# Final row LayerNorm: centring moved to VectorE, scaling to ScalarE, with a one-row software pipeline

A Trainium2 kernel in raw Bass, reviewed for correctness before it was run.

## The reference

~~~python
import jax, jax.numpy as jnp
from jax import lax
import numpy as np
D_MODEL = 1024
BATCH = 1
SEQ = 1024
DEPTH = 1
HEAD_DIM = 64
N_Q_HEADS = D_MODEL // HEAD_DIM
N_KV_HEADS = N_Q_HEADS // 4
GQA_GROUP = N_Q_HEADS // N_KV_HEADS
ATTN_WIDTH = N_Q_HEADS * HEAD_DIM
KV_WIDTH = N_KV_HEADS * HEAD_DIM
WINDOW = 128
BLOCK = 128
CONV_WIDTH = D_MODEL
CONV_K = 3
D_FF = -(-8 * D_MODEL // (3 * 256)) * 256
SPLIT_SIZES = (ATTN_WIDTH, KV_WIDTH, KV_WIDTH, CONV_WIDTH, CONV_WIDTH, CONV_WIDTH, D_MODEL, D_MODEL)
IN_WIDTH = sum(SPLIT_SIZES)
SPLIT_POINTS = np.cumsum(SPLIT_SIZES)[:-1].tolist()
ALPHA = (2.0 * DEPTH) ** 0.25
BETA = (8.0 * DEPTH) ** -0.25
LN_EPS = 1e-5
NEG_INF = -1e30
kernel_name = "hybrid_shortconv_swa_sink_alibi_deepnorm"
def layer_norm(x, g, b):
    xf = x.astype(jnp.float32)
    mu = jnp.mean(xf, axis=-1, keepdims=True)
    var = jnp.mean(jnp.square(xf - mu), axis=-1, keepdims=True)
    y = (xf - mu) * lax.rsqrt(var + LN_EPS) * g.astype(jnp.float32) + b.astype(jnp.float32)
    return y.astype(x.dtype)
def alibi_slopes(n_heads):
    return np.array([2.0 ** (-8.0 * (i + 1) / n_heads) for i in range(n_heads)], dtype=np.float32)
def short_conv_mixer(b_gate, c_gate, h, conv_w):
    u = c_gate * h
    rhs = conv_w[:, None, :].astype(u.dtype)
    y = lax.conv_general_dilated(u, rhs, window_strides=(1,), padding=[(CONV_K - 1, 0)],
                                 dimension_numbers=('NWC', 'WIO', 'NWC'),
                                 feature_group_count=CONV_WIDTH)
    return b_gate * y
def sliding_window_attention(q, k, v, sinks):
    bsz, seq = q.shape[0], q.shape[1]
    nblk = seq // BLOCK
    qb = q.reshape(bsz, nblk, BLOCK, N_KV_HEADS, GQA_GROUP, HEAD_DIM)
    def band(t):
        tb = t.reshape(bsz, nblk, BLOCK, N_KV_HEADS, HEAD_DIM)
        prev = jnp.pad(tb[:, :-1], ((0, 0), (1, 0), (0, 0), (0, 0), (0, 0)))
        return jnp.concatenate([prev, tb], axis=2)
    kb, vb = band(k), band(v)
    scores = jnp.einsum('bnqkgd,bnskd->bnkgqs', qb, kb).astype(jnp.float32) * (HEAD_DIM ** -0.5)
    qi = np.arange(BLOCK)[:, None]
    kj = np.arange(2 * BLOCK)[None, :]
    dist = BLOCK + qi - kj
    in_window = (dist >= 0) & (dist < WINDOW)
    key_pos = (np.arange(nblk)[:, None] - 1) * BLOCK + np.arange(2 * BLOCK)[None, :]
    valid = in_window[None] & (key_pos >= 0)[:, None, :]
    slopes = alibi_slopes(N_Q_HEADS).reshape(N_KV_HEADS, GQA_GROUP)
    bias = -slopes[:, :, None, None] * np.abs(dist).astype(np.float32)[None, None]
    scores = jnp.where(valid[None, :, None, None], scores + bias, NEG_INF)
    sink = sinks.astype(jnp.float32).reshape(N_KV_HEADS, GQA_GROUP)[:, :, None, None]
    m = jnp.maximum(jnp.max(scores, axis=-1, keepdims=True), sink)
    p = jnp.exp(scores - m)
    probs = p / (jnp.sum(p, axis=-1, keepdims=True) + jnp.exp(sink - m))
    out = jnp.einsum('bnkgqs,bnskd->bnqkgd', probs.astype(v.dtype), vb)
    return out.reshape(bsz, seq, ATTN_WIDTH)
def setup_inputs(seed: int = 0) -> dict:
    key = jax.random.key(seed)
    ks = jax.random.split(key, 13)
    f32 = jnp.float32
    x = jax.random.normal(ks[0], (BATCH, SEQ, D_MODEL), f32)
    w_in = jax.random.normal(ks[1], (DEPTH, D_MODEL, IN_WIDTH), f32) * D_MODEL ** -0.5
    conv_w = jax.random.normal(ks[2], (DEPTH, CONV_K, CONV_WIDTH), f32) * CONV_K ** -0.5
    attn_sinks = jax.random.normal(ks[3], (DEPTH, N_Q_HEADS), f32) * 0.5
    w_out = jax.random.normal(ks[4], (DEPTH, D_MODEL, D_MODEL), f32) * (D_MODEL ** -0.5 * BETA)
    ln1_g = 1.0 + 0.02 * jax.random.normal(ks[5], (DEPTH, D_MODEL), f32)
    ln1_b = 0.02 * jax.random.normal(ks[6], (DEPTH, D_MODEL), f32)
    w_gate = jax.random.normal(ks[7], (DEPTH, D_MODEL, D_FF), f32) * D_MODEL ** -0.5
    w_up = jax.random.normal(ks[8], (DEPTH, D_MODEL, D_FF), f32) * D_MODEL ** -0.5
    w_down = jax.random.normal(ks[9], (DEPTH, D_FF, D_MODEL), f32) * (D_FF ** -0.5 * BETA)
    ln2_g = 1.0 + 0.02 * jax.random.normal(ks[10], (DEPTH, D_MODEL), f32)
    ln2_b = 0.02 * jax.random.normal(ks[11], (DEPTH, D_MODEL), f32)
    return {"x": x, "w_in": w_in, "conv_w": conv_w, "attn_sinks": attn_sinks, "w_out": w_out,
            "ln1_g": ln1_g, "ln1_b": ln1_b, "w_gate": w_gate, "w_up": w_up, "w_down": w_down,
            "ln2_g": ln2_g, "ln2_b": ln2_b}
def reference(x, w_in, conv_w, attn_sinks, w_out, ln1_g, ln1_b, w_gate, w_up, w_down, ln2_g, ln2_b):
    bsz, seq = x.shape[0], x.shape[1]
    for l in range(DEPTH):
        proj = jnp.einsum('bsd,de->bse', x, w_in[l])
        q, k, v, cb, cc, ch, g_conv, g_attn = jnp.split(proj, SPLIT_POINTS, axis=-1)
        y_conv = short_conv_mixer(cb, cc, ch, conv_w[l])
        y_attn = sliding_window_attention(q, k, v, attn_sinks[l])
        merged = jax.nn.sigmoid(g_conv) * y_conv + jax.nn.sigmoid(g_attn) * y_attn
        mix = jnp.einsum('bse,ed->bsd', merged, w_out[l])
        x = layer_norm(ALPHA * x + mix, ln1_g[l], ln1_b[l])
        hid = jax.nn.silu(jnp.einsum('bsd,df->bsf', x, w_gate[l])) * jnp.einsum('bsd,df->bsf', x, w_up[l])
        ffn = jnp.einsum('bsf,fd->bsd', hid, w_down[l])
        x = layer_norm(ALPHA * x + ffn, ln2_g[l], ln2_b[l])
    return x.reshape(bsz, seq, D_MODEL)
_drawn_inputs = setup_inputs
def setup_inputs(seed=0):
    import zlib
    import numpy as np
    out = dict(_drawn_inputs(seed))
    spreads = {}
    factors = {'attn_sinks': 7.906, 'ln2_g': 2.923, 'ln2_b': 2.83}
    for name, (base, spread) in spreads.items():
        noise = np.random.default_rng([zlib.crc32(name.encode()), seed]).standard_normal(out[name].shape)
        drawn = base * np.exp(spread * noise) if base else spread * noise
        out[name] = __import__('jax').numpy.asarray(drawn.astype(out[name].dtype))
    for name, factor in factors.items():
        out[name] = (out[name] * factor).astype(out[name].dtype)
    return out
~~~

## The kernel before

This version passed the check below.

Parts that the change does not touch are left out, as marked.

~~~python
from contextlib import ExitStack
import numpy as np
import concourse.bass as bass
from concourse import mybir
F32 = mybir.dt.float32
F32R = mybir.dt.float32r
ALU = mybir.AluOpType
ACT = mybir.ActivationFunctionType
AX_X = mybir.AxisListType.X
P = 128
D = 1024
S = 1024
DT = D // P
HALF = 512
HD = 64
NQ, NKV = 16, 4
G = NQ // NKV
NB = S // P
DFF = 2816
FT = DFF // P
NG = FT // 2
ALPHA = 2.0 ** 0.25
EPS = 1e-5
NEG = -1e30
SCALE = HD ** -0.5
COL_Q, COL_K, COL_V = 0, D, D + NKV * HD
COL_CB = COL_V + NKV * HD
COL_CC, COL_CH, COL_GC, COL_GA = (COL_CB + D * n for n in (1, 2, 3, 4))
PRO_TILES = 4
TILES = [("q", 0), ("q", 1), ("ga", 0), ("ga", 1)] + [(x, j) for j in (0, 1) for x in ("cc", "ch", "gc", "cb")]
PRO_UNITS = [(0, 0), (1, 0), (0, 1), (1, 1), (2, 0), (2, 1), (3, 0), (3, 1)]
NT = len(TILES)
IN_TILES = PRO_TILES + NKV * NT
OUT_TILES = 2 * DT
COLS = {"q": COL_Q, "ga": COL_GA, "cc": COL_CC, "ch": COL_CH, "cb": COL_CB, "gc": COL_GC}
# ... lines 36 to 48 left out
STEPS = head_schedule()
WARM = [26, 4, 4, 4, 0]
LAST = [("unit", 0), ("rows", 0), ("unit", 1), ("silu", 0), ("rows", 1), ("unit", 2), ("rows", 2), ("unit", 3),
        ("silu", 1)] + [("rows", i) for i in range(3, NB)]
SOFT = 8
def turned(n, kb):
    return 0 if n == 0 else 2 * n - 1 + kb
NTURN = 2 * NB - 1
def build(nc, x, w_in, conv_w, sinks, w_out, ln1_g, ln1_b, w_gate, w_up, w_down, ln2_g, ln2_b, out):
    ctx = ExitStack()
    with ctx:
        def sem(name):
            return ctx.enter_context(nc.semaphore(name))
        def sb(stack, name, shape, dt=F32):
            return stack.enter_context(nc.sbuf_tensor(name, shape, dt))
# ... lines 64 to 136 left out
        ps = ctx.enter_context(nc.psum_tensor("ps", [P, 8, HALF], F32))
        SCORE, TURN, OUT = 3, 5, 7
# ... lines 139 to 146 left out
        k_copied, v_copied, v_turned, v_kept = sem("k_copied"), sem("v_copied"), sem("v_turned"), sem("v_kept")
        prep_act, prep_dve = sem("head_prep_act"), sem("head_prep_dve")
        q_hi_s, q_lo_s = sem("q_hi_done"), sem("q_lo_done")
        ga_s, cc_s, gc_s = sem("ga_tanh_done"), sem("cc_copied"), sem("gc_tanh_done")
        conv_s = sem("conv_step")
        scores_s, soft_s, exp_s = sem("scores_done"), sem("softmax_step"), sem("exp_done")
        turn_s, pt_hi_s, pt_lo_s = sem("probs_turned"), sem("pt_hi_done"), sem("pt_lo_done")
        values_s, olo_s, o_s = sem("values_done"), sem("o_lo_copied"), sem("o_step")
        merge_s = sem("merge_done")
        m_hi_s, m_lo_s, xsum_s = sem("m_hi_done"), sem("m_lo_done"), sem("x_sum_done")
        out_s, res_s = sem("out_unit_done"), sem("res_tile_done")
        acc_s, cen_s, sq_s = sem("channel_sum_step"), sem("centred"), sem("squared")
        even_s, odd_s, stat_s = sem("even_squares_step"), sem("odd_squares_step"), sem("stat_done")
        std_s, inv_s, norm_s = sem("std_done"), sem("inverse_done"), sem("normalised")
        n_hi_s, n_lo_s, scaled_s = sem("norm_hi_done"), sem("norm_lo_done"), sem("residual_scaled")
        fw_in = [sem(f"ffn_w_landed{i}") for i in range(6)]
        fw_hi_s, fw_lo_s = sem("ffn_w_hi_done"), sem("ffn_w_lo_done")
        f_s, d_s = sem("gate_up_unit_done"), sem("down_unit_done")
        silu_s, hid_s, add_s = sem("silu_act_step"), sem("hidden_step"), sem("down_added")
        rows_in = sem("ln2_rows_in")
        ot_s, bn_s, std2_s, inv2_s = sem("rows_turned"), sem("row_stats_step"), sem("row_std_done"), sem("row_inverse_done")
        rcen_s, rgam_s, rout_s = sem("rows_centred"), sem("rows_scaled"), sem("rows_done")
        last_s = sem("last_half_row_done")
        stored = [sem(f"stored{i}") for i in range(4)]
        block = ctx.enter_context(nc.Block())
        def half(h):
            return slice(h * HALF, (h + 1) * HALF)
        def blk(n):
            return slice(n * P, (n + 1) * P)
        def fp(ap):
            return ap.bitcast(F32)
        def unit_bank(u):
            return u % 3
        def consumed(k, u):
            kind, j = TILES[u // 2]
            h = u % 2
            if kind == "q":
                return q_lo_s, 8 * k + 4 * j + 2 * h + 2
            if kind == "ga":
                return ga_s, 4 * k + 2 * j + h + 1
            if kind == "cc":
                return cc_s, 4 * k + 2 * j + h + 1
            if kind == "gc":
# ... lines 190 to 207 left out
        OB = 4
        MEAN, VAR, INV = 6, 7, 5
        ROW_BANKS = [4, 6, 4, 6, 0, 2, 4, 6]
        def row_out(i):
            return raw_b[:, i % 4].rearrange("p t c -> p (t c)") if i % 4 < 2 else raw_d[:, i % 4 - 2]
        def row_banks(i):
            return ps[:, ROW_BANKS[i]:ROW_BANKS[i] + 2, :]
        @block.sync
        def _(sp):
            def load_w(tile_slot, w, col):
                src = w[0, :, bass.ds(col, P)].rearrange("(t p) c -> p t c", p=P)
                sp.dma_start(raw[:, tile_slot], src).then_inc(w_in_s[tile_slot], 16)
            for i in range(NB):
                sp.dma_start(xs[:, i, :], x[0, blk(i), :]).then_inc(x_in[i], 16)
                if i in (0, 3):
                    load_w(i // 3, w_in, COL_V + P * (i // 3))
            with nc.allow_non_contiguous_dma(reason="per-channel parameters, loaded once"):
                sp.dma_start(snk[:], sinks[0:1, :].partition_broadcast(P)).then_inc(params_in, 16)
                for t in range(3):
                    sp.dma_start(cw[:, :, t], conv_w[0, t].rearrange("(m p) -> p m", p=P)).then_inc(params_in, 16)
                for dst, src in ((lng, ln1_g), (lnb, ln1_b)):
                    sp.dma_start(dst[:], src[0].rearrange("(m p) -> p m", p=P)).then_inc(params_in, 16)
            for t in (2, 3):
                sp.wait_ge(w_lo_s, t - 1)
                load_w(t % 2, w_in, COL_K + P * (t - 2))
            with sp.Fori(0, NKV) as k:
                for i, (kind, j) in enumerate(TILES):
                    sp.wait_ge(w_lo_s, k * NT + (PRO_TILES + i - 1))
                    load_w(i % 2, w_in, k * (2 * P) + (COLS[kind] + P * j))
            def load_ffn(g, s):
# ... lines 238 to 240 left out
                else:
                    src = w_down[0, bass.ds(g * (2 * P) + P * (s - 4), P), :]
                sp.dma_start(ffn_raw(s), src).then_inc(fw_in[s], 16)
            for v in range(OUT_TILES):
                sp.wait_ge(w_lo_s, IN_TILES + v - 1)
                load_w(v % 2, w_out, P * (v % DT))
                if v == DT:
                    sp.wait_ge(merge_s, 2 * NKV)
                    load_ffn(0, 0)
                    load_ffn(0, 1)
            for s in (2, 3):
                sp.wait_ge(w_lo_s, IN_TILES + OUT_TILES - 3 + s)
                load_ffn(0, s)
            sp.wait_ge(out_s, OUT_TILES)
            load_ffn(0, 4)
            load_ffn(0, 5)
            with sp.Fori(1, NG) as g:
                for s in range(6):
                    sp.wait_ge(fw_lo_s, g * 6 + (s - 5))
                    load_ffn(g, s)
            sp.wait_ge(scaled_s, 2 * DT)
            for n, row in enumerate((ln2_g, ln2_b)):
                sp.dma_start(ln2_rows[:, n, :], row[0:1, :].partition_broadcast(P)).then_inc(rows_in, 16)
            for i in range(NB - 1):
                sp.wait_ge(rout_s, i + 1)
                sp.dma_start(out[0, blk(i), :], row_out(i)).then_inc(stored[i % 4], 16)
            i = NB - 1
            for b, half_done in enumerate((rout_s, last_s)):
                sp.wait_ge(half_done, NB if b == 0 else 1)
                sp.dma_start(out[0, blk(i), half(b)], row_out(i)[:, half(b)]).then_inc(stored[i % 4], 16)
            for i in range(4):
                sp.wait_ge(stored[i], 16 * (NB // 4 + (i == 3)))
        @block.gpsimd
        def _(pool):
            pool.memset(ident[:], 0.0).then_inc(tables, 1)
            pool.wait_ge(tables, 1)
            pool.affine_select(out=ident[:], in_=ident[:], compare_op=ALU.not_equal, fill=1.0, base=0,
                               pattern=[[-1, P]], channel_multiplier=1).then_inc(tables, 1)
            pool.memset(mean_of[:], 1.0 / D).then_inc(tables, 1)
            pool.memset(eps[:], EPS).then_inc(tables, 1)
            pool.memset(u_pad[:, 0:2], 0.0).then_inc(tables, 1)
            pool.iota(negdist[:], pattern=[[1, 2 * P]], base=-P, channel_multiplier=-1,
                      allow_small_or_imprecise_dtypes=True).then_inc(tables, 1)
            pool.memset(mask[:], 0.0).then_inc(tables, 1)
            pool.wait_ge(tables, 7)
            pool.affine_select(out=mask[:], in_=mask[:], compare_op=ALU.is_ge, fill=NEG, base=P,
                               pattern=[[-1, 2 * P]], channel_multiplier=1).then_inc(tables, 1)
            pool.wait_ge(tables, 8)
            pool.affine_select(out=mask[:], in_=mask[:], compare_op=ALU.is_ge, fill=NEG, base=-1,
                               pattern=[[1, 2 * P]], channel_multiplier=-1).then_inc(tables, 1)
# ... lines 291 to 297 left out
            def merge(k, h):
                pool.wait_ge(conv_s, k * 24 + (23 + h))
                pool.wait_ge(o_s, k * (3 * NB) + (3 * NB // 2) * (h + 1))
                both = res[:, bass.ds(k * 2, 2), half(h)]
                pool.tensor_tensor(both, both, tga[:, :, half(h)], ALU.add).then_inc(merge_s, 1)
            with pool.Fori(0, NKV) as k:
                for i in range(NT):
# ... lines 305 to 311 left out
            def channel_sum(q, m):
# ... lines 313 to 319 left out
                else:
                    pool.wait_ge(acc_s, 7 * q + m - 1)
                pool.tensor_tensor(acc[:], first, res[:, m, half(q)], ALU.add).then_inc(acc_s, 1)
            def even_squares(q):
                for m in (2, 4, 6):
                    pool.wait_ge(sq_s, 8 * q + m + 1)
                    if m > 2:
                        pool.wait_ge(even_s, 3 * q + m // 2 - 1)
                    pool.tensor_tensor(sq_acc[:, 0], sq_acc[:, 0], sq[:, 0], ALU.add).then_inc(even_s, 1)
            def out_low_part(v):
                pool.wait_ge(w_hi_s, IN_TILES + v + 1)
# ... lines 331 to 338 left out
                out_low_part(v)
            ffn_low_part(0, 0)
            for v in range(3):
                channel_sum(1, v)
            out_low_part(14)
            channel_sum(1, 3)
            out_low_part(15)
            channel_sum(1, 4)
            ffn_low_part(0, 1)
            channel_sum(1, 5)
            ffn_low_part(0, 2)
            channel_sum(1, 6)
            channel_sum(1, 7)
            ffn_low_part(0, 3)
            even_squares(1)
            ffn_low_part(0, 4)
            ffn_low_part(0, 5)
            with pool.Fori(1, NG) as g:
                for s in range(6):
                    ffn_low_part(g, s)
            pool.wait_ge(rows_in, 32)
            for i in range(NB):
                cols = slice(0, HALF if i == NB - 1 else D)
                pool.wait_ge(rgam_s, i + 1)
                pool.tensor_tensor(row_out(i)[:, cols], row_out(i)[:, cols], ln2_rows[:, 1, cols],
                                   ALU.add).then_inc(rout_s, 1)
        @block.scalar
        def _(act):
            def high_part(landed, slot, free, count):
                act.wait_ge(w_in_s[slot], landed)
                if free is not None:
                    act.wait_ge(free, count)
                act.activation(w_hi[:, slot], raw[:, slot], ACT.Copy).then_inc(w_hi_s, 1)
            def x_high(i):
                act.wait_ge(x_turned, i + 1)
                st, cg = i // 2, i % 2
                act.activation(act_hi[:, 4 * cg:4 * cg + 4, blk(st)],
                               ps[:, 4 + i % 4, :].rearrange("p (c s) -> p c s", c=4), ACT.Copy).then_inc(x_hi_s, 1)
            for i in range(16):
                x_high(i)
                if i == 1:
                    high_part(16, 0, None, 0)
                if i == 7:
                    high_part(16, 1, None, 0)
            for n, (t, h) in enumerate(PRO_UNITS):
                act.wait_ge(unit_s, n + 1)
                bank = ps[:, unit_bank(n + 1), :]
                if t < 2:
                    if n >= 2:
                        act.wait_ge(v_turned, n - 1)
                    act.activation(yc[:, half(n % 2)], bank, ACT.Copy).then_inc(v_copied, 1)
                else:
                    j = t - 2
                    for e in range(2):
                        for to in range(2):
                            act.activation(res[to * HD:(to + 1) * HD, 2 * (2 * j + e), half(h)],
                                           bank[e * HD:(e + 1) * HD, :], ACT.Copy).then_inc(k_copied, 1)
                if (t, h) in ((0, 1), (1, 1), (2, 1)):
                    high_part(16 * ((t + 2) // 2 + 1), t % 2, unit_s, n + 1)
            act.wait_ge(v_kept, 8)
            act.wait_ge(k_copied, 16)
            with act.Fori(0, NKV) as k:
                high_part(k * (16 * NT // 2) + 16 * ((PRO_TILES + 1) // 2 + 1), 1, unit_s,
                          k * (2 * NT) + 2 * PRO_TILES)
                act.activation(ks_hi[:], res[:, bass.ds(k * 2, 1), :].rearrange("p a s -> p (a s)"), ACT.Copy).then_inc(prep_act, 1)
                act.activation(vs[:, :, 0:HD],
                               res[:, bass.ds(k * 2 + 1, 1), 0:NB * HD].rearrange("p a (b d) -> p (a b) d", b=NB),
                               ACT.Copy).then_inc(prep_act, 1)
                for step, n in STEPS:
                    if step == "unit":
# ... lines 409 to 414 left out
                        if kind == "q":
                            for e in range(2):
                                rows = slice(e * HD, (e + 1) * HD)
                                act.activation(q_st[rows, 2 * j + e, half(h)], bank[rows, :],
                                               ACT.Copy).then_inc(q_hi_s, 1)
                        elif kind == "ga":
                            act.activation(tga[:, j, half(h)], bank, ACT.Tanh, scale=0.5).then_inc(ga_s, 1)
                        elif kind == "cc":
                            if j:
                                act.wait_ge(conv_s, k * 24 + 12)
                            act.activation(ccs[:, half(h)], bank, ACT.Copy).then_inc(cc_s, 1)
                        elif kind == "gc":
                            if j:
                                act.wait_ge(conv_s, k * 24 + 10)
                            act.activation(tgc[:, half(h)], bank, ACT.Tanh, scale=0.5).then_inc(gc_s, 1)
                        if h == 1 and n < 2 * NT - 1:
                            i = n // 2
# ... lines 432 to 459 left out
            def ffn_high_part(g, s, free, count):
                act.wait_ge(fw_in[s], (g + 1) * 16)
                act.wait_ge(free, count)
                act.activation(ffn_hi(s), ffn_raw(s), ACT.Copy).then_inc(fw_hi_s, 1)
            def squares(q, ms=range(DT)):
                for m in ms:
# ... lines 466 to 470 left out
            def root(q):
                act.wait_ge(stat_s, 3 * q + 2)
                act.activation(std[:], ps[:, VAR, 0:4], ACT.Sqrt, bias=eps[:]).then_inc(std_s, 1)
            def norm_high(q, ms):
                for m in ms:
                    act.wait_ge(norm_s, 8 * q + m + 1)
                    act.activation(act_hi[:, m, half(q)], res[:, m, half(q)], ACT.Identity,
                                   bias=lnb[:, m:m + 1]).then_inc(n_hi_s, 1)
            def out_high_part(v):
                act.wait_ge(w_in_s[v % 2], 16 * ((IN_TILES + v) // 2 + 1))
                act.wait_ge(out_s, out_slot_free(v))
                act.activation(out_hi(v), raw[:, v % 2], ACT.Copy).then_inc(w_hi_s, 1)
            act.wait_ge(params_in, 16 * 6)
            out_high_part(2)
# ... lines 485 to 501 left out
            def silu(g, h, t):
                act.wait_ge(f_s, g * 8 + (4 * h + 2 * t + 1))
                if h:
                    act.wait_ge(hid_s, g * 12 + (3 * t + 1))
                act.activation(tanh_g[:, t], ps[:, 2 * t, :], ACT.Tanh, scale=0.5).then_inc(silu_s, 1)
                act.wait_ge(hid_s, g * 12 + (6 * h + 3 * t + 2))
                act.activation(hid_hi[:, t, half(h)], hid[:, t], ACT.Copy, scale=0.5).then_inc(silu_s, 1)
            squares(1)
            silu(0, 0, 0)
            root(1)
            norm_high(1, range(DT))
            silu(0, 0, 1)
            ffn_high_part(0, 4, out_s, OUT_TILES)
            ffn_high_part(0, 5, out_s, OUT_TILES)
            with act.Fori(0, NG - 1) as g:
                silu(g, 1, 0)
                silu(g, 1, 1)
                for s in range(4):
                    ffn_high_part(g + 1, s, f_s, g * 8 + 8)
                for s in (4, 5):
                    ffn_high_part(g + 1, s, d_s, g * 16 + 16)
                act.wait_ge(hid_s, g * 12 + 12)
                silu(g + 1, 0, 0)
                silu(g + 1, 0, 1)
            def row_centre(i):
                act.wait_ge(bn_s, 4 * i + 3)
                act.activation(std2[:, i % 2:i % 2 + 1], mv[:, i % 2, 1:2], ACT.Sqrt, bias=eps[:]).then_inc(std2_s, 1)
                act.wait_ge(bn_s, 4 * i + 4)
                if i >= 4:
                    act.wait_ge(stored[i % 4], 16 * (i // 4))
                for bs in ((0, 2),) if i < NB - 1 else ((0, 1), (1, 2)):
                    cols = slice(bs[0] * HALF, bs[1] * HALF)
                    act.activation(row_out(i)[:, cols].rearrange("p (b s) -> p b s", s=HALF),
                                   row_banks(i)[:, bs[0]:bs[1]], ACT.Identity,
                                   bias=neg_mean[:, i % 2:i % 2 + 1]).then_inc(rcen_s, 1)
            for step, n in LAST:
                if step == "silu":
                    silu(NG - 1, 1, n)
                elif step == "rows":
                    row_centre(n)
        @block.vector
        def _(dve):
            dve.wait_ge(tables, 13)
            for i in range(16):
                dve.wait_ge(x_hi_s, i + 1)
                st, cg = i // 2, i % 2
                dst = (slice(None), slice(4 * cg, 4 * cg + 4), blk(st))
                dve.tensor_tensor(act_lo[dst], ps[:, 4 + i % 4, :].rearrange("p (c s) -> p c s", c=4),
                                  fp(act_hi[dst]), ALU.subtract).then_inc(x_lo_s, 1)
            for i in range(4):
                j, h = PRO_UNITS[i]
                dve.wait_ge(v_turned, i + 1)
                src = ps[:, 3 + i % 2, :].rearrange("p (b e d) -> p e b d", b=4, e=2)
                for e in range(2):
                    dst = res[:, 2 * (2 * j + e) + 1, 4 * HD * h:4 * HD * (h + 1)].rearrange("p (b d) -> p b d", b=4)
                    dve.tensor_copy(dst, src[:, e]).then_inc(v_kept, 1)
            dve.wait_ge(params_in, 16 * 6)
            with dve.Fori(0, NKV) as k:
                def prep_done(n):
                    dve.wait_ge(prep_dve, k * 9 + n)
                dve.wait_ge(prep_act, k * 2 + 1)
# ... lines 563 to 568 left out
                for g in range(G):
                    dve.scalar_tensor_tensor(out=bias[:, g], in0=negdist[:], scalar=slope[:, g:g + 1], in1=mask[:],
                                             op0=ALU.mult, op1=ALU.add).then_inc(prep_dve, 1)
                prep_done(6)
                dve.tensor_scalar(slope[:], slope[:], 2.0 ** (-8.0 * G / NQ), None, ALU.mult).then_inc(prep_dve, 1)
                dve.tensor_copy(snkc[:], snk[:, bass.ds(k * G, G)]).then_inc(prep_dve, 1)
                dve.tensor_copy(cwc[:], cw[:, bass.ds(k * 2, 2), :]).then_inc(prep_dve, 1)
# ... lines 576 to 579 left out
                def unit(n):
# ... lines 581 to 585 left out
                    if kind == "q":
                        for e in range(2):
                            rows, other = slice(e * HD, (e + 1) * HD), slice((1 - e) * HD, (2 - e) * HD)
                            dve.wait_ge(q_hi_s, k * 8 + (4 * j + 2 * h + 2))
                            dve.tensor_tensor(q_st[other, 2 * j + e, cols], bank[rows, :],
                                              fp(q_st[rows, 2 * j + e, cols]), ALU.subtract).then_inc(q_lo_s, 1)
                    elif kind == "ch":
                        dve.wait_ge(unit_s, done)
                        dve.wait_ge(cc_s, k * 4 + (2 * j + h + 1))
                        conv_done(j, 4 * h)
                        dve.tensor_tensor(u_pad[:, 2 + h * HALF:2 + (h + 1) * HALF], bank, ccs[:, cols],
                                          ALU.mult).then_inc(conv_s, 1)
                        conv_done(j, 4 * h + 1)
                        dve.tensor_scalar(yc[:, cols], u_pad[:, h * HALF:(h + 1) * HALF], cwc[:, j, 0:1], None,
                                          ALU.mult).then_inc(conv_s, 1)
                        for t in (1, 2):
                            conv_done(j, 4 * h + 1 + t)
                            dve.scalar_tensor_tensor(out=yc[:, cols], in0=u_pad[:, h * HALF + t:(h + 1) * HALF + t],
                                                     scalar=cwc[:, j, t:t + 1], in1=yc[:, cols], op0=ALU.mult,
                                                     op1=ALU.add).then_inc(conv_s, 1)
                    elif kind == "gc":
                        dve.wait_ge(gc_s, k * 4 + (2 * j + h + 1))
                        conv_done(j, 8 + h)
                        dve.scalar_tensor_tensor(out=yc[:, cols], in0=tgc[:, cols], scalar=1.0, in1=yc[:, cols],
                                                 op0=ALU.add, op1=ALU.mult).then_inc(conv_s, 1)
                    elif kind == "cb":
                        dve.wait_ge(unit_s, done)
# ... lines 613 to 701 left out
            def normalise_half(q, ms):
                dve.wait_ge(stat_s, 3 * q + 3)
                dve.wait_ge(sq_s, 8 * q + 8)
                for m in ms:
                    tile = res[:, m, half(q)]
                    dve.scalar_tensor_tensor(out=tile, in0=tile, scalar=lng[:, m:m + 1], in1=ps[:, INV, :],
                                             op0=ALU.mult, op1=ALU.mult).then_inc(norm_s, 1)
                    if m > ms[0]:
                        norm_low(q, m - 1)
                norm_low(q, ms[-1])
            def scale_residual(q):
                dve.wait_ge(n_lo_s, 8 * q + 8)
                for m in range(DT):
                    dve.tensor_scalar(res[:, m, half(q)], res[:, m, half(q)], lnb[:, m:m + 1], ALPHA,
                                      ALU.add, ALU.mult).then_inc(scaled_s, 1)
            dve.memset(inv[:], 0.0).then_inc(res_s, OB)
            for m in range(DT):
                mixer_low(0, m)
            for v in range(OUT_TILES):
# ... lines 721 to 725 left out
                dve.scalar_tensor_tensor(out=res[:, m, half(h)], in0=res[:, m, half(h)], scalar=ALPHA,
                                         in1=ps[:, v % OB, :], op0=ALU.mult, op1=ALU.add).then_inc(res_s, 1)
                if h == 0:
                    mixer_low(1, m)
# ... lines 730 to 739 left out
            def hidden(g, h, t):
# ... lines 741 to 743 left out
                dve.scalar_tensor_tensor(out=hid[:, t], in0=tanh_g[:, t], scalar=1.0, in1=ps[:, 2 * t, :],
                                         op0=ALU.add, op1=ALU.mult).then_inc(hid_s, 1)
                dve.wait_ge(f_s, g * 8 + (4 * h + 2 * t + 2))
                dve.wait_ge(hid_s, g * 12 + (6 * h + 3 * t + 1))
                dve.tensor_tensor(hid[:, t], hid[:, t], ps[:, 2 * t + 1, :], ALU.mult).then_inc(hid_s, 1)
                dve.wait_ge(silu_s, g * 8 + (4 * h + 2 * t + 2))
                dve.scalar_tensor_tensor(out=hid_lo[:, t, half(h)], in0=hid[:, t], scalar=0.5,
# ... lines 751 to 753 left out
            centre(1)
            hidden(0, 0, 0)
            invert(1)
            normalise_half(1, range(DT))
            hidden(0, 0, 1)
            scale_residual(1)
            dve.wait_ge(scaled_s, 2 * DT)
            def add_down(g, v):
                h, m = v // DT, v % DT
                dve.wait_ge(d_s, g * 16 + (v + 1))
                dve.tensor_tensor(res[:, m, half(h)], res[:, m, half(h)], ps[:, 4 + v % 4, :],
                                  ALU.add).then_inc(add_s, 1)
            with dve.Fori(0, NG - 1) as g:
                hidden(g, 1, 0)
                hidden(g, 1, 1)
                for v in range(2 * DT):
                    add_down(g, v)
                dve.wait_ge(add_s, g * 16 + 16)
                dve.wait_ge(hid_s, g * 12 + 12)
                hidden(g + 1, 0, 0)
                hidden(g + 1, 0, 1)
            def row_stats(i):
                k = i % 2
                for b in range(2):
                    dve.wait_ge(ot_s, 2 * i + b + 1)
                    dve.bn_stats(bn[:, k, b], row_banks(i)[:, b]).then_inc(bn_s, 1)
                dve.wait_ge(bn_s, 4 * i + 2)
                dve.bn_aggr(mv[:, k], bn[:, k].rearrange("p b s -> p (b s)")).then_inc(bn_s, 1)
                dve.wait_ge(bn_s, 4 * i + 3)
                dve.tensor_scalar(neg_mean[:, k:k + 1], mv[:, k, 0:1], -1.0, None, ALU.mult).then_inc(bn_s, 1)
            def row_scale(i):
                k = i % 2
                dve.wait_ge(std2_s, i + 1)
                dve.reciprocal(inv2[:, k:k + 1], std2[:, k:k + 1]).then_inc(inv2_s, 1)
                dve.wait_ge(inv2_s, i + 1)
                for b in range(1 if i < NB - 1 else 2):
                    cols = slice(0, D) if i < NB - 1 else half(b)
                    dve.wait_ge(rcen_s, i + b + 1)
                    dve.scalar_tensor_tensor(out=row_out(i)[:, cols], in0=row_out(i)[:, cols],
                                             scalar=inv2[:, k:k + 1], in1=ln2_rows[:, 0, cols], op0=ALU.mult,
                                             op1=ALU.mult).then_inc(rgam_s, 1)
            dve.wait_ge(rows_in, 32)
            for step, n in LAST:
                if step == "silu":
                    hidden(NG - 1, 1, n)
                elif step == "rows":
                    row_stats(n)
                    row_scale(n)
            last = row_out(NB - 1)[:, half(1)]
            dve.wait_ge(rgam_s, NB + 1)
            dve.tensor_tensor(last, last, ln2_rows[:, 1, half(1)], ALU.add).then_inc(last_s, 1)
        @block.tensor
        def _(pe):
            def product(bank, w_h, w_l, a_hi, a_lo, tiles, ready=None):
                for t in range(tiles):
                    if ready is not None:
                        ready(t)
                    pe.matmul(bank, w_h(t), a_hi(t), start=(t == 0), stop=False)
                    pe.matmul(bank, w_h(t), a_lo(t), start=False, stop=False)
                    last = pe.matmul(bank, w_l(t), a_hi(t), start=False, stop=(t == tiles - 1))
                return last
            def project(slot, h, bank, ready=None):
                return product(ps[:, bank, :], lambda t: w_hi[:, slot, t], lambda t: w_lo[:, slot, t],
                               lambda t: act_hi[:, t, half(h)], lambda t: act_lo[:, t, half(h)], DT, ready)
            pe.wait_ge(tables, 2)
            def warm_up(n):
                for _ in range(n):
                    pe.transpose(ps[:, 3, 0:P], ident[:], ident[:])
            def turn_x(i):
                st, cg = i // 2, i % 2
                pe.wait_ge(x_in[st], 16)
                if i >= 4:
                    pe.wait_ge(x_lo_s, i - 3)
                for c in range(4):
                    last = pe.transpose(ps[:, 4 + i % 4, blk(c)], xs[:, st, blk(4 * cg + c)], ident[:])
                last.then_inc(x_turned, 1)
            def turn_v(i):
                pe.wait_ge(v_copied, i + 1)
                if i >= 2:
                    pe.wait_ge(v_kept, 2 * (i - 1))
                for b in range(4):
                    last = pe.transpose(ps[:, 3 + i % 2, blk(b)], yc[:, (i % 2) * HALF + b * P:(i % 2) * HALF + (b + 1) * P],
                                        ident[:])
                last.then_inc(v_turned, 1)
            def weave(at, ready=None):
                def hook(t):
# ... lines 840 to 867 left out
            with pe.Fori(0, NKV) as k:
                for step, n in STEPS:
# ... lines 870 to 899 left out
                    else:
# ... lines 901 to 904 left out
                        for kb in kbs:
                            for part in (pt_hi, pt_lo):
                                last = pe.matmul(ps[:, OUT, :], vs[:, n - 1 + kb, :], part[:, kb],
                                                 start=(kb == kbs[0] and part is pt_hi),
                                                 stop=(kb == 1 and part is pt_lo))
                        last.then_inc(values_s, 1)
                pe.wait_ge(gc_s, k * 4 + 4)
                pe.wait_ge(conv_s, k * 24 + 23)
# ... lines 913 to 916 left out
            def variance(q):
                pe.wait_ge(even_s, 3 * (q + 1))
                pe.wait_ge(odd_s, 3 * (q + 1))
                for b in range(4):
                    for part in range(2):
                        last = pe.matmul(ps[:, VAR, b:b + 1], sq_acc[:, part, blk(b)], mean_of[:, 0:1],
                                         start=(part == 0), stop=(part == 1))
                last.then_inc(stat_s, 1)
            def spread(q):
                pe.wait_ge(inv_s, q + 1)
                for b in range(4):
                    last = pe.matmul(ps[:, INV, blk(b)], inv[:, b:b + 1].broadcast_to([P, P]), ident[:],
                                     start=True, stop=True)
                last.then_inc(stat_s, 1)
            def project_out(h, v, w, bank, at={}):
                pe.wait_ge(w_lo_s, v + (IN_TILES + 1))
# ... lines 933 to 961 left out
                gate_up(0, 0, s, weave(head_hooks.get(s, {}),
                                       (lambda t: pe.wait_ge(n_lo_s, t + 1)) if s == 0 else None))
            def second_half(g, s):
                pe.wait_ge(hid_s, g * 12 + (3 * (s // 2) + 1 + s % 2))
                gate_up(g, 1, s, (lambda t: pe.wait_ge(n_lo_s, DT + t + 1)) if s == 0 else None)
            with pe.Fori(0, NG - 1) as g:
                for s in range(4):
                    second_half(g, s)
                for h in range(2):
                    for m in range(DT):
                        down(g, h, m)
                for s in range(4):
                    pe.wait_ge(hid_s, g * 12 + (6 + 3 * (s // 2) + 1 + s % 2))
                    gate_up(g + 1, 0, s)
                pe.wait_ge(add_s, g * 16 + 2 * DT)
            def last_rows(i):
                g = NG - 1
                pe.wait_ge(hid_s, g * 12 + 6 * (i // 4 + 1))
                if i == 0:
                    pe.wait_ge(fw_lo_s, g * 6 + 6)
                if ROW_BANKS[i] in ROW_BANKS[:i]:
                    pe.wait_ge(rcen_s, max(j for j in range(i) if ROW_BANKS[j] == ROW_BANKS[i]) + 1)
                for b in range(2):
                    bank = row_banks(i)[:, b]
                    for c in range(4):
                        pe.matmul(bank[:, blk(c)], res[:, 4 * b + c, blk(i)], ident[:], is_transpose=True,
                                  start=(c == 0), stop=False)
                    for t in range(2):
                        pe.matmul(bank, hid_hi[:, t, blk(i)], wd_hi[:, t, half(b)], start=False, stop=False)
                        pe.matmul(bank, hid_hi[:, t, blk(i)], wd_lo[:, t, half(b)], start=False, stop=False)
                        last = pe.matmul(bank, hid_lo[:, t, blk(i)], wd_hi[:, t, half(b)], start=False, stop=(t == 1))
                    last.then_inc(ot_s, 1)
            for step, n in LAST:
                if step == "unit":
                    second_half(NG - 1, n)
                elif step == "rows":
                    last_rows(n)
_INS = ["x", "w_in", "conv_w", "attn_sinks", "w_out", "ln1_g", "ln1_b", "w_gate", "w_up", "w_down", "ln2_g", "ln2_b"]
def kernel(**inputs):
    import concourse.bacc as bacc
    from concourse.bass_utils import run_bass_kernel_spmd
    nc = bacc.Bacc("TRN2", target_bir_lowering=False, num_devices=1)
    arrays, args = {}, []
    for name in _INS:
        a = np.ascontiguousarray(inputs[name])
        arrays[f"in_{name}"] = a
        args.append(nc.dram_tensor(f"in_{name}", a.shape, mybir.dt.from_np(a.dtype), kind="ExternalInput").ap())
    out = nc.dram_tensor("out", (1, S, D), F32, kind="ExternalOutput").ap()
# ... lines 1010 to 1013 left out
~~~

## The change

The last LayerNorm handles eight row blocks while TensorE is still finishing the down projection. The change has VectorE read each PSUM row, subtract the mean and multiply by gamma in one fused instruction. ScalarE then multiplies by the reciprocal standard deviation, and GpSimd adds beta. The work of row i-1 is placed between the two statistics instructions of row i, so that waits on the square root overlap useful work; the last row finishes entirely on VectorE in two halves that are stored separately.

~~~diff
--- before.py
+++ after.py
@@ -164,9 +164,9 @@
         f_s, d_s = sem("gate_up_unit_done"), sem("down_unit_done")
         silu_s, hid_s, add_s = sem("silu_act_step"), sem("hidden_step"), sem("down_added")
         rows_in = sem("ln2_rows_in")
         ot_s, bn_s, std2_s, inv2_s = sem("rows_turned"), sem("row_stats_step"), sem("row_std_done"), sem("row_inverse_done")
-        rcen_s, rgam_s, rout_s = sem("rows_centred"), sem("rows_scaled"), sem("rows_done")
+        rgam_s, rscl_s, rout_s = sem("rows_centred"), sem("rows_scaled"), sem("rows_done")
         last_s = sem("last_half_row_done")
         stored = [sem(f"stored{i}") for i in range(4)]
         block = ctx.enter_context(nc.Block())
         def half(h):
@@ -264,10 +264,10 @@
             for i in range(NB - 1):
                 sp.wait_ge(rout_s, i + 1)
                 sp.dma_start(out[0, blk(i), :], row_out(i)).then_inc(stored[i % 4], 16)
             i = NB - 1
-            for b, half_done in enumerate((rout_s, last_s)):
-                sp.wait_ge(half_done, NB if b == 0 else 1)
+            for b in range(2):
+                sp.wait_ge(last_s, b + 1)
                 sp.dma_start(out[0, blk(i), half(b)], row_out(i)[:, half(b)]).then_inc(stored[i % 4], 16)
             for i in range(4):
                 sp.wait_ge(stored[i], 16 * (NB // 4 + (i == 3)))
         @block.gpsimd
@@ -356,13 +356,11 @@
             with pool.Fori(1, NG) as g:
                 for s in range(6):
                     ffn_low_part(g, s)
             pool.wait_ge(rows_in, 32)
-            for i in range(NB):
-                cols = slice(0, HALF if i == NB - 1 else D)
-                pool.wait_ge(rgam_s, i + 1)
-                pool.tensor_tensor(row_out(i)[:, cols], row_out(i)[:, cols], ln2_rows[:, 1, cols],
-                                   ALU.add).then_inc(rout_s, 1)
+            for i in range(NB - 1):
+                pool.wait_ge(rscl_s, i + 1)
+                pool.tensor_tensor(row_out(i), row_out(i), ln2_rows[:, 1, :], ALU.add).then_inc(rout_s, 1)
         @block.scalar
         def _(act):
             def high_part(landed, slot, free, count):
                 act.wait_ge(w_in_s[slot], landed)
@@ -522,24 +520,26 @@
                     ffn_high_part(g + 1, s, d_s, g * 16 + 16)
                 act.wait_ge(hid_s, g * 12 + 12)
                 silu(g + 1, 0, 0)
                 silu(g + 1, 0, 1)
-            def row_centre(i):
+            def row_root(i):
                 act.wait_ge(bn_s, 4 * i + 3)
+                if i >= 2:
+                    act.wait_ge(inv2_s, i - 1)
                 act.activation(std2[:, i % 2:i % 2 + 1], mv[:, i % 2, 1:2], ACT.Sqrt, bias=eps[:]).then_inc(std2_s, 1)
-                act.wait_ge(bn_s, 4 * i + 4)
-                if i >= 4:
-                    act.wait_ge(stored[i % 4], 16 * (i // 4))
-                for bs in ((0, 2),) if i < NB - 1 else ((0, 1), (1, 2)):
-                    cols = slice(bs[0] * HALF, bs[1] * HALF)
-                    act.activation(row_out(i)[:, cols].rearrange("p (b s) -> p b s", s=HALF),
-                                   row_banks(i)[:, bs[0]:bs[1]], ACT.Identity,
-                                   bias=neg_mean[:, i % 2:i % 2 + 1]).then_inc(rcen_s, 1)
+            def row_scale(i):
+                act.wait_ge(inv2_s, i + 1)
+                act.wait_ge(rgam_s, i + 1)
+                act.activation(row_out(i), row_out(i), ACT.Copy, scale=inv2[:, i % 2:i % 2 + 1]).then_inc(rscl_s, 1)
+            def row_act(i):
+                if i:
+                    row_scale(i - 1)
+                row_root(i)
             for step, n in LAST:
                 if step == "silu":
                     silu(NG - 1, 1, n)
                 elif step == "rows":
-                    row_centre(n)
+                    row_act(n)
         @block.vector
         def _(dve):
             dve.wait_ge(tables, 13)
             for i in range(16):
@@ -771,38 +771,56 @@
                 dve.wait_ge(add_s, g * 16 + 16)
                 dve.wait_ge(hid_s, g * 12 + 12)
                 hidden(g + 1, 0, 0)
                 hidden(g + 1, 0, 1)
-            def row_stats(i):
+            def row_stats(i, b):
+                dve.wait_ge(ot_s, 2 * i + b + 1)
+                dve.bn_stats(bn[:, i % 2, b], row_banks(i)[:, b]).then_inc(bn_s, 1)
+            def row_mean(i):
                 k = i % 2
-                for b in range(2):
-                    dve.wait_ge(ot_s, 2 * i + b + 1)
-                    dve.bn_stats(bn[:, k, b], row_banks(i)[:, b]).then_inc(bn_s, 1)
                 dve.wait_ge(bn_s, 4 * i + 2)
+                if i >= 2:
+                    dve.wait_ge(std2_s, i - 1)
                 dve.bn_aggr(mv[:, k], bn[:, k].rearrange("p b s -> p (b s)")).then_inc(bn_s, 1)
                 dve.wait_ge(bn_s, 4 * i + 3)
                 dve.tensor_scalar(neg_mean[:, k:k + 1], mv[:, k, 0:1], -1.0, None, ALU.mult).then_inc(bn_s, 1)
-            def row_scale(i):
+            def row_centre(i):
                 k = i % 2
-                dve.wait_ge(std2_s, i + 1)
-                dve.reciprocal(inv2[:, k:k + 1], std2[:, k:k + 1]).then_inc(inv2_s, 1)
-                dve.wait_ge(inv2_s, i + 1)
+                dve.wait_ge(bn_s, 4 * i + 4)
+                if i >= 4:
+                    dve.wait_ge(stored[i % 4], 16 * (i // 4))
                 for b in range(1 if i < NB - 1 else 2):
                     cols = slice(0, D) if i < NB - 1 else half(b)
-                    dve.wait_ge(rcen_s, i + b + 1)
-                    dve.scalar_tensor_tensor(out=row_out(i)[:, cols], in0=row_out(i)[:, cols],
-                                             scalar=inv2[:, k:k + 1], in1=ln2_rows[:, 0, cols], op0=ALU.mult,
-                                             op1=ALU.mult).then_inc(rgam_s, 1)
+                    banks = row_banks(i).rearrange("p b s -> p (b s)")
+                    dve.scalar_tensor_tensor(out=row_out(i)[:, cols], in0=banks[:, cols], scalar=neg_mean[:, k:k + 1],
+                                             in1=ln2_rows[:, 0, cols], op0=ALU.add, op1=ALU.mult).then_inc(rgam_s, 1)
+            def row_inverse(i):
+                dve.wait_ge(std2_s, i + 1)
+                if i >= 2:
+                    dve.wait_ge(rscl_s, i - 1)
+                dve.reciprocal(inv2[:, i % 2:i % 2 + 1], std2[:, i % 2:i % 2 + 1]).then_inc(inv2_s, 1)
+            def rows(i):
+                row_stats(i, 0)
+                if i:
+                    row_inverse(i - 1)
+                    row_centre(i - 1)
+                row_stats(i, 1)
+                row_mean(i)
             dve.wait_ge(rows_in, 32)
             for step, n in LAST:
                 if step == "silu":
                     hidden(NG - 1, 1, n)
                 elif step == "rows":
-                    row_stats(n)
-                    row_scale(n)
-            last = row_out(NB - 1)[:, half(1)]
-            dve.wait_ge(rgam_s, NB + 1)
-            dve.tensor_tensor(last, last, ln2_rows[:, 1, half(1)], ALU.add).then_inc(last_s, 1)
+                    rows(n)
+            n = NB - 1
+            row_centre(n)
+            row_inverse(n)
+            dve.wait_ge(inv2_s, NB)
+            for b in range(2):
+                cols = half(b)
+                dve.wait_ge(rgam_s, NB + b)
+                dve.scalar_tensor_tensor(out=row_out(n)[:, cols], in0=row_out(n)[:, cols], scalar=inv2[:, n % 2:n % 2 + 1],
+                                         in1=ln2_rows[:, 1, cols], op0=ALU.mult, op1=ALU.add).then_inc(last_s, 1)
         @block.tensor
         def _(pe):
             def product(bank, w_h, w_l, a_hi, a_lo, tiles, ready=None):
                 for t in range(tiles):
@@ -979,9 +997,9 @@
                 pe.wait_ge(hid_s, g * 12 + 6 * (i // 4 + 1))
                 if i == 0:
                     pe.wait_ge(fw_lo_s, g * 6 + 6)
                 if ROW_BANKS[i] in ROW_BANKS[:i]:
-                    pe.wait_ge(rcen_s, max(j for j in range(i) if ROW_BANKS[j] == ROW_BANKS[i]) + 1)
+                    pe.wait_ge(rgam_s, max(j for j in range(i) if ROW_BANKS[j] == ROW_BANKS[i]) + 1)
                 for b in range(2):
                     bank = row_banks(i)[:, b]
                     for c in range(4):
                         pe.matmul(bank[:, blk(c)], res[:, 4 * b + c, blk(i)], ident[:], is_transpose=True,
~~~

## The check

The check is the build for the chip, then a run in the instruction-level simulator with its race detector on. The run must end, and the outputs must be finite and agree with the reference within bounds. The ways it can end:

A. it passes
B. a data race: two accesses to the same memory (SBUF, PSUM or DRAM) that nothing orders, a PSUM bank conflict among them
C. a semaphore race: a wait that different increments can meet, or an increment or clear that is not ordered with a wait and can change what the wait sees
D. deadlock or hang: instructions wait on each other for ever, whether the build finds the cycle, the simulator stops, or the run times out
E. NaN or inf turns up in an output or on the way
F. wrong values: finite, but they differ from the reference by more than the check allows
G. a read of memory that was never written or still holds another tile's data, or an access out of bounds
H. the build refuses the kernel: no space, an operand or instruction that the hardware rules do not allow, or a check of the builder such as low-precision accumulation
I. the chip stops the program with an error

## The review, before the run

**PSUM banks (the main risk).** `ROW_BANKS` is 4, 6, 4, 6, 0, 2, 4, 6.
- The last reader of a row's banks is now VectorE in `row_centre`, and TensorE waits on `rgam_s` instead of `rcen_s`.
- `rgam_s` is i+1 after row i for i < 7, then 8 and 9. Rows 2, 3, 6 and 7 wait for 1, 2, 3 and 4, which are the centrings of rows 0, 1, 2 and 3.
- The statistics reads come earlier on the same in-order engine.
- Rows 4 and 5 use banks 0 to 3 and are covered by the unchanged `hid_s` wait of 12.
- While VectorE centres row i-1, TensorE may be filling row i, which always has other banks.

**Output buffers.** `row_out(i)` passes from VectorE (`rgam_s`) to ScalarE (`rscl_s`), GpSimd (`rout_s`) and the store.
- Reuse by row i, for i >= 4, waits `stored[i % 4]` at `16 * (i // 4)` in VectorE's `row_centre`.
- The buffers were FFN weight staging. VectorE writes row 0 only after `ot_s`, and TensorE raised `ot_s` only after `fw_lo_s` reached `g * 6 + 6`. GpSimd's last weight reads are therefore finished, and ScalarE's come before those.

**Two-slot statistics.**
- `mv`: `bn_aggr(i)` waits `std2_s >= i-1`, which is the root of row i-2.
- `std2`: `row_root(i)` waits `inv2_s >= i-1`, which is the reciprocal of row i-2.
- `inv2`: `row_inverse(i)` waits `rscl_s >= i-1`, which is the scaling of row i-2.
- `neg_mean`: its readers and writer are now all on VectorE. `row_centre(i-2)` precedes the `bn_s` waits of `row_mean(i-1)`, which a later VectorE instruction satisfies.

**Counts.**
- `row_act` runs `row_scale(0..6)`, so `rscl_s` reaches 7, matching GpSimd's seven trips and SP's seven waits on `rout_s`.
- `last_s` gets two increments, awaited at 1 and 2.
- `stored[3]` gets 16 + 32 = 48, matching `16 * (2 + 1)`.

**Semaphore order.** `row_centre(i-1)` waits `bn_s >= 4i` after `row_stats(i, 0)` has been issued, whose increment gives 4i+1. Both increments come from VectorE, which completes in order, so 4i means the negated mean is written. The passing kernel relied on the same thing: ScalarE waits on each `norm_s` value while later VectorE increments are already queued. The final waits `rgam_s >= NB + b` are the same pattern.

**Deadlock.** In VectorE's `rows(i)`, the inverse of i-1 needs `row_root(i-1)`, which ScalarE issues in its previous row step. It also needs at most `row_scale(i-3)`.
- ScalarE's `row_scale(i-1)` needs only the inverse and centring early in `rows(i)`, and `row_root(i)` then needs `row_mean(i)`. No arrow points back.
- TensorE row 2 needs the centring of row 0, which sits in `rows(1)` and needs only the first half of row 1 from TensorE.
- The silu steps sit at the same place in each list. `rows(0)` has no wait on ScalarE, so `hidden(…, 1, 0)` is reached.
- At the tail, `row_inverse(7)` needs `std2_s` 8, from ScalarE's last step. That step needs the inverse of row 6, done in `rows(7)`.

**Operands.** The fused centring has one PSUM tensor, `banks`; the Trainium skill's "PSUM — Partial Sum Buffer" permits one for VectorE. Its 1024 columns span two adjacent banks, as the old ScalarE read did, and the skill's advanced details allow a multi-bank read.

`ACT.Copy` with `scale=inv2[...]` is new here, since earlier Copy calls used an immediate scale. The skill's page on ScalarE activation tables says scale may be a per-partition pointer whichever table is read, and the bias stays immediate. This call deserves the least trust.

**Numerics.** ((x − mean)·gamma)·inv + beta only reorders fp32 products. Every row is fully written before it is read, including both halves of row 7.

Chances: A 88%, B 3%, C 2%, D 2%, E 0.5%, F 1.5%, G 0.5%, H 2%, I 0.5%.

Forecast: A.

## The result

The version passed the check. It also gave the right result on a Trainium2 chip.

## An earlier try

An earlier version of this change failed with a semaphore race:

~~~text
SemaphoreRace: DVE (I-2435) increments semaphore 177:rows_done from 7 to 8 and is not ordered after SP (I-278)'s wait for it >= 5, which can be met by Pool (I-552) (incremented it to 5) and also by this update: on hardware the wait may pass after either.
~~~

From that version to this one:

~~~diff
--- before.py
+++ after.py
@@ -259,20 +259,20 @@
                     sp.wait_ge(fw_lo_s, g * 6 + (s - 5))
                     load_ffn(g, s)
             sp.wait_ge(scaled_s, 2 * DT)
             for n, row in enumerate((ln2_g, ln2_b)):
                 sp.dma_start(ln2_rows[:, n, :], row[0:1, :].partition_broadcast(P)).then_inc(rows_in, 16)
             for i in range(NB - 1):
                 sp.wait_ge(rout_s, i + 1)
                 sp.dma_start(out[0, blk(i), :], row_out(i)).then_inc(stored[i % 4], 16)
             i = NB - 1
-            for b, half_done in enumerate((rout_s, last_s)):
-                sp.wait_ge(half_done, NB if b == 0 else 1)
+            for b in range(2):
+                sp.wait_ge(last_s, b + 1)
                 sp.dma_start(out[0, blk(i), half(b)], row_out(i)[:, half(b)]).then_inc(stored[i % 4], 16)
             for i in range(4):
                 sp.wait_ge(stored[i], 16 * (NB // 4 + (i == 3)))
         @block.gpsimd
         def _(pool):
             pool.memset(ident[:], 0.0).then_inc(tables, 1)
             pool.wait_ge(tables, 1)
             pool.affine_select(out=ident[:], in_=ident[:], compare_op=ALU.not_equal, fill=1.0, base=0,
                                pattern=[[-1, P]], channel_multiplier=1).then_inc(tables, 1)
@@ -809,23 +809,23 @@
             for step, n in LAST:
                 if step == "silu":
                     hidden(NG - 1, 1, n)
                 elif step == "rows":
                     rows(n)
             n = NB - 1
             row_centre(n)
             row_inverse(n)
             dve.wait_ge(inv2_s, NB)
-            for b, done in enumerate((rout_s, last_s)):
+            for b in range(2):
                 cols = half(b)
                 dve.wait_ge(rgam_s, NB + b)
                 dve.scalar_tensor_tensor(out=row_out(n)[:, cols], in0=row_out(n)[:, cols], scalar=inv2[:, n % 2:n % 2 + 1],
-                                         in1=ln2_rows[:, 1, cols], op0=ALU.mult, op1=ALU.add).then_inc(done, 1)
+                                         in1=ln2_rows[:, 1, cols], op0=ALU.mult, op1=ALU.add).then_inc(last_s, 1)
         @block.tensor
         def _(pe):
             def product(bank, w_h, w_l, a_hi, a_lo, tiles, ready=None):
                 for t in range(tiles):
                     if ready is not None:
                         ready(t)
                     pe.matmul(bank, w_h(t), a_hi(t), start=(t == 0), stop=False)
                     pe.matmul(bank, w_h(t), a_lo(t), start=False, stop=False)
                     last = pe.matmul(bank, w_l(t), a_hi(t), start=False, stop=(t == tiles - 1))
~~~

## Why

**Who raises `rows_done`.** The earlier try decides this place. It differed only in where VectorE's two closing instructions put their increments, `for b, done in enumerate((rout_s, last_s))`, and in SP's matching waits, `rout_s` at 8 and `last_s` at 1. There `rout_s` took seven increments from GpSimd and an eighth from VectorE.

The number in the tool text can be counted out. VectorE reaches that eighth increment after `row_centre(7)`, which waits `stored[3]` at 16. Row 3's store was issued after SP's wait for `rout_s` at 4, so SP's waits 1 to 4 are ordered before that increment. Nothing orders the wait for 5. With GpSimd at four, VectorE's increment could have made five, and row 4 would have been stored before beta was added.

In this version `rout_s` is raised only by GpSimd and `last_s` only by VectorE. SP waits `last_s` at 1 and 2. Moving that increment, and SP's wait for it, to `last_s` is the shown difference between race and pass.

**PSUM reuse.** TensorE's rows 2, 3, 6 and 7 wait `rgam_s` at 1, 2, 3 and 4, the centrings of rows 0, 1, 2 and 3. VectorE is now the last reader of a row's banks and the only engine that raises `rgam_s`. Had the wait moved to `rscl_s`, it would still come after the centring, only later (not run). Had it been dropped, TensorE could overwrite banks not yet centred (not run).

**Pipeline distance.** TensorE row 2 waits for the centring of row 0, which VectorE runs in `rows(1)` between the two statistics reads of row 1. TensorE produces row 1 before row 2, so `rows(1)` can proceed. With the centring one row later, after `row_stats(2, 0)`, VectorE would wait for TensorE's row 2 while row 2 waited for that centring (not run).

**Two-slot statistics.** Every slot is reused two rows later, and the added guards count correctly: `std2_s` at i-1 before `bn_aggr`, `inv2_s` at i-1 before the square root, `rscl_s` at i-1 before the reciprocal. Other waits seem to cover the same ground. `rows(i)` has already waited `std2_s` at i in `row_inverse(i - 1)`. `row_act(i)` has already waited `inv2_s` at i. `std2_s` at i+1 comes from ScalarE after `row_scale(i - 1)`. Whether the detector needs the explicit guards was not run.

**Same-engine increments.** `row_centre(i - 1)` waits `bn_s` at 4i when `row_stats(i, 0)` may already have made it 4i+1. Both increments are VectorE's, in order. The detector accepted this, and rejected the earlier try where a second engine joined in.

**Output buffers.** For rows 0 to 6, `row_out(i)` passes through `rgam_s`, `rscl_s`, `rout_s` and the store; row 7 goes through `rgam_s` and `last_s`. Reuse waits `stored[i % 4]` at 16, now on VectorE, the new first writer. `stored[3]` ends at 48.

**Numbers.** ((x − mean)·gamma)·inv + beta is the same formula with its products reordered. `ACT.Copy` with `scale=inv2[...]` built and gave right values.

No run removes any other wait, so the evidence shows that the whole set passed, not which members are needed.

## On a chip

The run on a Trainium2 chip gave the right result, so the per-partition scale on `ACT.Copy` and the read across two PSUM banks held there too. What stays open is other timings: by the Trainium skill's page "PSUM — Partial Sum Buffer", two engines on one bank and quadrant collide only when they overlap in time, so freedom from that rests on the waits in the code, such as those on `rgam_s`, `ot_s` and, for rows 4 and 5, `hid_s`, rather than on one clean run.

## The review in hindsight

The forecast was right. Its steps on the bank count (rows 2, 3, 6 and 7 against `rgam_s` at 1 to 4), on the two-slot guards and on `bn_s`, where both increments come from one in-order engine, agree with the code.

There is one gap, though what the step says is right. The "Counts" step checked totals: `rscl_s` at 7 matched "GpSimd's seven trips and SP's seven waits", and `last_s` had "two increments, awaited at 1 and 2". It never asked which engines raise each semaphore. The earlier try passes a check of totals as well: seven plus one on `rout_s`, one on `last_s`, all awaited. The "Semaphore order" step asked the right question, but only for `bn_s` and the final `rgam_s` waits.

The least trust went to `ACT.Copy` with a pointer scale, which held. The hand-over of the last row's first half from GpSimd to VectorE was the place where a near version failed, and the changed lines show it: GpSimd loses its eighth trip and VectorE takes over the work that trip announced.

## What to carry to other kernels

When a change moves the last piece of a stage to another engine, list for each semaphore which engines raise it, not only how many increments it gets. If a second engine raises a counter, check whether each earlier wait on it is ordered before that engine's increment; where it is not, a wait meant for one producer may be met by the other. A separate semaphore for the moved piece removed the race here. Increments from one in-order engine did not trouble the detector, even when later ones were already queued.
